# A change to a kernel

A Trainium2 kernel in raw Bass. Each change is traced through the code before it is run; then its result is given, and at the end why.

## The inputs

From the reference program:

~~~python
D_MODEL = 1024
BATCH = 1
SEQ = 128
DEPTH = 2
DEC_BATCH = 1
DEC_SEQ = 128
PAST_LEN = 128
GRID_W = 64
NORM_EPS = 1e-6
MLA_HEADS = 4
MLA_NOPE = 128
MLA_ROPE = 64
MLA_V = 128
Q_LORA = 384
KV_LORA = 256
ROPE_BASE = 10000.0
MLA_SCALE = (MLA_NOPE + MLA_ROPE) ** -0.5
Q_BLOCK = 128
GDN_HEADS = 4
GDN_DK = 64
GDN_DV = 64
GDN_CONV = 3
GDN_CHUNK = 64
RWKV_HEADS = 4
RWKV_N = 64
RWKV_W_LORA = 64
RWKV_A_LORA = 64
RWKV_G_LORA = 128
RWKV_GN_EPS = 64e-5
N_EXPERTS = 64
TOP_K = 8
N_GROUPS = 8
TOPK_GROUPS = 4
D_EXPERT = 256
D_SHARED = 256
ROUTE_SCALE = 2.5
MOE_BLOCK = 128
MLA_W = MLA_HEADS * MLA_V
GDN_QK = GDN_HEADS * GDN_DK
GDN_W = GDN_HEADS * GDN_DV
RWKV_W = RWKV_HEADS * RWKV_N
MIX_W = MLA_W + GDN_W + RWKV_W
GDN_CONV_CH = 2 * GDN_QK + GDN_W
P_MLA = Q_LORA + KV_LORA + MLA_ROPE
P_GDN = GDN_CONV_CH + GDN_W + 4 * GDN_HEADS
P_RWKV = 3 * RWKV_W + 2 * RWKV_W_LORA + 2 * RWKV_A_LORA + RWKV_G_LORA
P_IN = P_MLA + P_GDN + P_RWKV
~~~

The reference program's inputs, by name, type and shape:

~~~text
x_prompt: float32 [1, 128, 1024]
x_sample: float32 [1, 128, 1024]
cache_mla_ckv: float32 [1, 2, 128, 256]
cache_mla_kpe: float32 [1, 2, 128, 64]
state_gdn: float32 [1, 2, 2, 4, 64, 64]
state_rwkv: float32 [1, 2, 2, 4, 64, 64]
c: float32 [1, 1024]
c_ctx: float32 [1024]
ada_w: float32 [2, 1024, 6144]
ada_b: float32 [2, 6144]
norm1: float32 [2, 1024]
w_in: float32 [2, 1024, 2896]
mla_q_norm: float32 [2, 384]
mla_w_uq: float32 [2, 384, 768]
mla_kv_norm: float32 [2, 256]
mla_w_ukv: float32 [2, 256, 1024]
gdn_conv: float32 [2, 3, 768]
gdn_a_log: float32 [2, 2, 4]
gdn_dt_bias: float32 [2, 2, 4]
gdn_norm: float32 [2, 64]
rwkv_mu_prev: float32 [2, 1152]
rwkv_mu_next: float32 [2, 1152]
rwkv_w0: float32 [2, 2, 256]
rwkv_w2: float32 [2, 2, 64, 256]
rwkv_a0: float32 [2, 2, 256]
rwkv_a2: float32 [2, 2, 64, 256]
rwkv_g2: float32 [2, 128, 256]
rwkv_k_k: float32 [2, 256]
rwkv_k_a: float32 [2, 256]
rwkv_r_k: float32 [2, 4, 64]
rwkv_gn_w: float32 [2, 256]
rwkv_gn_b: float32 [2, 256]
w_out: float32 [2, 1024, 1024]
norm2: float32 [2, 1024]
moe_router: float32 [2, 1024, 64]
moe_bias: float32 [2, 64]
moe_w_gu: float32 [2, 64, 1024, 512]
moe_w_down: float32 [2, 64, 256, 1024]
shared_w_gu: float32 [2, 1024, 512]
shared_w_down: float32 [2, 256, 1024]
norm_f: float32 [1024]
~~~

## The kernel

This version passes the check below. Parts that the changes do not touch are left out, as marked.

~~~python
from contextlib import ExitStack
import numpy as np
import concourse.bass as bass
from concourse import mybir
F32 = mybir.dt.float32
I32 = mybir.dt.int32
BF16 = mybir.dt.bfloat16
F32R = mybir.dt.float32r
U32 = mybir.dt.uint32
ALU = mybir.AluOpType
ACT = mybir.ActivationFunctionType
AX = mybir.AxisListType.X
# ... lines 13 to 15 left out
LAYERS = 2
# ... lines 17 to 21 left out
GRID_W = 64
ROPE_BASE = 10000.0
N = 64
GN_EPS = 64e-5
P_MLA = QL + KVL + ROPE
Z_G = P_MLA
Z_GATE = Z_G + 3 * HEADS * N
Z_AB = Z_GATE + HEADS * N
Z_R = Z_AB + 4 * HEADS
Z_K, Z_V = Z_R + 256, Z_R + 512
Z_WD, Z_AD, Z_GD = Z_R + 768, Z_R + 896, Z_R + 1024
P_IN = Z_R + 1152
ZC = 6
ZW = [512] * 5 + [P_IN - 2560]
EXPERTS = 64
FF = 256
ROUTE_SCALE = 2.5
TOP_K = 8
BIG = 1e30
CAP = 64
PAIRS_MAIN = EXPERTS // 2
# ... lines 43 to 49 stand in the diff
TURNED = T + 2 * PARTS
LEVELS = 6
CONV = 384
SHIFTED = [Z_G + CONV * c for c in range(2)] + [Z_R + CONV * c for c in range(3)]
CONSTS = {}
CW = 0
for _n, _w in [("ident", 128), ("ones", 128), ("tri0", 128), ("tri1", 128), ("strict0", 128), ("strict1", 128),
               ("cen0", 128), ("cen1", 128), ("half0", 1), ("half1", 1),
               ("cos", 64), ("sin", 64), ("before", 64), ("iota", 2 * T + CAP), ("index", 64)] + \
              [(f"level{k}", 128) for k in range(LEVELS)] + [("eye", 64), ("far", 128)]:
    CONSTS[_n] = (CW, _w)
    CW += _w
def constants():
    p, f = np.arange(T)[:, None], np.arange(T)[None, :]
    c = {"ident": p == f, "ones": np.ones((T, T)), "tri0": p <= f, "tri1": p >= f, "strict0": p < f,
         "strict1": p > f, "cen0": (p <= f) * 1.0 - (p < T // 2), "cen1": (p >= f) * 1.0 - (p >= T // 2),
         "half0": p < T // 2, "half1": p >= T // 2}
    half = ROPE // 2
    inv = ROPE_BASE ** (-np.arange(0, half, 2) / half)
    ang = np.stack([(p // GRID_W) * inv[None], (p % GRID_W) * inv[None]], 1)
# ... lines 70 to 73 left out
    c["index"] = 1 + np.arange(EXPERTS)[None, :] + 0 * p
    c["before"] = np.broadcast_to((j < i).reshape(1, 64), (T, 64))
# ... lines 76 to 200 left out
def pieces(l):
# ... lines 202 to 207 left out
    return [(w, i % SLOTS) for i, w in enumerate(p)] + [(w, i % 2) for i, w in enumerate(spare)] + \
        [("router", 2), ("shared", 3)]
SLOTS = 4
# ... lines 211 to 217 left out
def parts_used(l, piece):
    la, j, q = piece[1:]
    before = [(a, b) for a in range(LAYERS) for b in range(3) if (a, b) < (la, j)]
    return sum(len(counted(*p)) for p in before) + counted(la, j).index(q) + 1
# ... lines 222 to 229 left out
def ring_before(l, s):
    return ring_pieces(l - 1, s) + 16 * (EXPERTS // SLOTS + PAIRS_MORE * (s < 2)) if l else 0
def ring_pieces(l, s):
    return ring_in_at(l, max(i for i, p in enumerate(PIECES[l]) if p[1] == s))
DOWN_LAYER = [16 * EXPERTS // SLOTS + 16 * PAIRS_MORE * (s < 2) + 16 * (s == 3) for s in range(SLOTS)]
def build(nc, a, consts, outs):
# ... lines 236 to 241 left out
    with ExitStack() as ctx:
        def sb(name, n, parts=128):
            return ctx.enter_context(nc.sbuf_tensor(name, [parts, n], F32))
        def sem(name):
            return ctx.enter_context(nc.semaphore(name))
        ring = [sb(f"ring{s}", 4096) for s in range(SLOTS)]
# ... lines 248 to 254 left out
        SP = sb("small_params", 3088)
        SM = sb("small", 2196)
        YR = ctx.enter_context(nc.sbuf_tensor("y_parts", [128, 2 * D], F32R))
        OHT = ctx.enter_context(nc.sbuf_tensor("onehot_turned", [128, 4 * T], F32R))
        most = ctx.enter_context(nc.sbuf_tensor("more_blocks", [128, 1 + 2 * MORE], I32))
# ... lines 260 to 377 left out
        down = [v3(W1[:, 2048 * s:2048 * s + 2048], 2) for s in range(SLOTS)]
# ... lines 379 to 388 left out
        for name, w in [("chosen", 128), ("pos", 128), ("cnt", 64), ("actT0", 256), ("actT1", 256),
                        ("oh0", 128), ("oh1", 128), ("parts", 64 * PARTS), ("part_f", 128), ("w_terms", 2 * PARTS), ("actT_0", 256), ("actT_1", 256),
                        ("first", 64), ("over", 64), ("scan", 64), ("slot", 64), ("hold", 64),
# ... lines 392 to 411 left out
        ring_in = [sem(f"ring_in{s}") for s in range(SLOTS)]
        down_in = [sem(f"down_in{s}") for s in range(SLOTS)]
# ... lines 414 to 466 left out
        rows_split = sem("rows_split")
        sh_full = sem("shared_gu_full")
        sh_silu = sem("shared_silu")
        sh_act = sem("shared_act")
        sh_turn = sem("shared_act_turned")
        sh_ready = sem("shared_actT_ready")
        sh_y = sem("shared_y_full")
        cnt_ready = sem("counts_ready")
        oh_ready = sem("onehot_ready")
        xT_full = sem("xT_full")
        xT = {"A": sem("xT_ready_a"), "V": sem("xT_ready_v")}
        g_full = sem("gu_full")
        silu_e = sem("pair_silu")
        act_done = sem("pair_act")
        t_full = sem("act_turned")
        t_ready = sem("turned_ready")
        y_full = sem("y_full")
        hi_ready = sem("y_hi_ready")
        lo_ready = sem("y_lo_ready")
        w_full = sem("slot_weights_full")
# ... lines 487 to 493 stand in the diff
        y_out = sem("y_out")
        narrow_turns = sem("narrow_turns")
        block = ctx.enter_context(nc.Block())
        @block.sync
        def _(sp):
            def chunk(ap):
                return ap.rearrange("a (k p) n -> p (a k) n", p=128)
            def pairs(ap):
                return ap.rearrange("a (p k) n -> p (a k) n", p=128)
            def blocks(ap):
                return ap.rearrange("a (h p k) n -> p (a h) k n", h=2, p=128)
            def whole(ap):
                return ap.rearrange("a (h p k) n -> p (a h) (k n)", h=2, p=128)
            c16 = v3(sm["c16"], 2)
            for g, src in enumerate((a["c_ctx"].rearrange("(a n) -> a n", a=1), a["c"])):
                sp.dma_start(c16[:, g, :], src.rearrange("a (p k) -> p (a k)", p=128)).then_inc(c_in, 16)
            for l in range(LAYERS):
                def piece(i, k, n, src):
                    held = held_by(l, i)
                    slot = PIECES[l][i][1]
# ... lines 514 to 535 left out
                for i, (what, _) in enumerate(PIECES[l]):
# ... lines 537 to 541 left out
                    if what[0] == "ada":
                        la, j, q = what[1:]
                        piece(i, 2, 2048, pairs(a["ada_w"][la:la + 1, :, 2048 * j:2048 * j + 2048])[:, 2 * q:2 * q + 2, :])
                        if l == 0 and i == SLOTS - 1:
# ... lines 546 to 556 left out
                    elif what == "router":
                        sp.wait_ge(mixed, l * 2 + 2)
                        piece(i, 2, 4 * EXPERTS, whole(a["moe_router"][l:l + 1, :, :]))
# ... lines 560 to 565 left out
                base = l * PAIRS_LAYER
# ... lines 567 to 570 left out
                def main_pair(p, u, first):
                    for i in range(2):
                        s = 2 * u + i
                        if first:
                            if s < 3:
                                sp.wait_ge(filled, tiles.filled(l, last_tile([w for w, t in PIECES[l] if t == s][-1])))
                            else:
                                sp.wait_ge(sh_full, l * 2 + 2)
                        elif i == 0:
                            sp.wait_ge(g_full, base + p - 1)
                        sp.nop().then_inc(own_step, 1)
                        load_gu(s, l * EXPERTS + 2 * p + i)
                    for i in range(2):
                        s = 2 * u + i
                        if first and s == 3:
                            sp.wait_ge(sh_y, l + 1)
                        elif not first and i == 0:
                            sp.wait_ge(y_full, base + p - 1)
                        sp.nop().then_inc(own_step, 1)
                        load_down(s, l * EXPERTS + 2 * p + i)
                for u in range(2):
                    main_pair(u, u, True)
# ... lines 593 to 595 left out
                with sp.Fori(1, PAIRS_MAIN // 2) as it:
                    for u in range(2):
                        main_pair(2 * it + u, u, False)
                sp.wait_ge(most_ready, l + 1)
                sp.nop().then_inc(own_step, 1)
                more_here = sp.value_load(most[0:1, 0:1], min_val=0, max_val=MORE)
                def more_pair(j, first=False):
                    e = [sp.value_load(most[0:1, bass.ds(2 * j + (1 + s), 1)], min_val=0, max_val=EXPERTS - 1)
                         for s in range(2)]
                    sp.wait_ge(g_full if first else y_full, base + j + (PAIRS_MAIN - first))
                    sp.nop().then_inc(own_step, 1)
                    for s in range(2):
                        load_gu(s, l * EXPERTS + e[s])
                    if first:
                        sp.wait_ge(y_full, base + (PAIRS_MAIN - 1))
                        sp.nop().then_inc(own_step, 1)
                    for s in range(2):
                        load_down(s, l * EXPERTS + e[s])
                def no_more(j, n):
                    sp.wait_ge(y_full, base + j + PAIRS_MAIN)
                    sp.nop().then_inc(own_step, 1)
# ... lines 617 to 634 stand in the diff
                sp.wait_ge(y_ready, g + 1)
                sp.dma_start(dst[0], xo[:, g, :]).then_inc(y_out, 16)
            sp.wait_ge(y_out, 32)
            sp.wait_ge(ckv_out, 32 * LAYERS)
            sp.wait_ge(state_out, 32 * LAYERS)
        @block.tensor
        def _(pe):
            def tile(l, name):
                settled[0] = False
                i = tiles.index[l][name]
                assert i == order[0], name
                order[0] += 1
                if i >= 8:
                    need(l, tiles.order[l][i - 8])
                return P[:, i % 8, :]
            def need(l, name):
                pe.wait_ge(empty[tiles.who[l][name]], tiles.emptied(l, name))
            def turn_narrow(out, src, unit):
                if not settled[0]:
                    pe.nop().then_inc(narrow_turns, 1)
# ... lines 655 to 660 left out
            for l in range(LAYERS):
# ... lines 662 to 1166 left out
                w = v3(piece("router")[:, 0:KD * EXPERTS], KD)
                for g in range(2):
                    b = tile(l, ("route", g))
                    need(l, ("h2", g, 1))
                    for k in range(KD):
                        last = mm(b[:, 0:EXPERTS], hT[:, k, 128 * g:128 * g + 128], w[:, k, :], k == 0, k == KD - 1)
# ... lines 1173 to 1198 left out
                pe.wait_ge(down_in[3], l * DOWN_LAYER[3] + 16)
# ... lines 1200 to 1214 left out
                base = l * PAIRS_LAYER
                turned_oh = v3(P[:, tb, 512 - 2 * TURNED:512], 2)
                def gather(i, n, free=None):
                    pe.wait_ge(oh_ready, n + 1)
                    if free is not None:
                        pe.wait_ge(lo_ready, 2 * free)
                    pe.nop().then_inc(narrow_turns, 1)
                    for k in range(KD):
                        for q, part in enumerate((rows_hi, rows_mid, rows_lo)):
                            for g in range(2):
                                last = pe.matmul(P[:, xy[k // 4], 128 * (k % 4):128 * (k % 4) + 128],
                                                 part[:, g, 128 * k:128 * k + 128], oh[i][:, g, :],
                                                 start=q == 0 and g == 0, stop=q == 2 and g == 1,
                                                 skip_group_check=True)
                    last.then_inc(xT_full, 1)
                def gate_up(i, n, s0, loaded, free=None):
                    for s in range(2):
                        pe.wait_ge(ring_in[s0 + s], loaded[s])
                    for eng in "AV":
                        pe.wait_ge(xT[eng], n + 1)
                    if free is not None:
                        pe.wait_ge(act_done, free)
                    pe.nop().then_inc(narrow_turns, 1)
                    for k in range(KD):
                        for s in range(2):
                            last = pe.matmul(P[64 * s:64 * s + 64, gb, :], xe[i][:, k, 64 * s:64 * s + 64],
                                             v3(ring[s0 + s][:, :], KD)[:, k, :], start=k == 0, stop=k == KD - 1,
                                             skip_group_check=True)
                    last.then_inc(g_full, 1)
                def turn(i, n, free=None):
                    pe.wait_ge(act_done, n + 1)
                    if free is not None:
                        pe.wait_ge(t_ready, free)
                    pe.nop().then_inc(narrow_turns, 1)
                    pe.wait_ge(w_ready, n + 1)
                    for f in range(2):
                        last = pe.transpose(P[:, tb, 128 * f:128 * f + 128], act_[i][:, 128 * f:128 * f + 128], ident)
                    last.then_inc(t_full, 1)
                def turn_onehot(i, n, free=None):
                    pe.wait_ge(oh_ready, n + 1)
                    if free is not None:
                        pe.wait_ge(t_ready, free)
                    pe.nop().then_inc(narrow_turns, 1)
                    for g in range(2):
                        last = mm(turned_oh[:, g, :], oh[i][:, g, :], identw[:, i, g, 0:TURNED], True, True)
                    last.then_inc(w_full, 1)
                def down_proj(i, n, s0, loaded, free=None):
                    for s in range(2):
                        pe.wait_ge(down_in[s0 + s], loaded[s])
                    pe.wait_ge(t_ready, n + 1)
                    if free is not None:
                        for eng in "AV":
                            pe.wait_ge(xT[eng], free)
                    pe.nop().then_inc(narrow_turns, 1)
                    for h in range(2):
                        for f in range(2):
                            for s in range(2):
                                last = pe.matmul(P[64 * s:64 * s + 64, xy[h], :], aeT[i][:, f, 64 * s:64 * s + 64],
# ... lines 1273 to 1301 stand in the diff
                    pe.wait_ge(identb_ready, 1)
                turn_onehot(0, base)
                for u in range(2):
                    main_pair(u, u, 0, first=True)
# ... lines 1306 to 1342 stand in the diff
                return ap[l:l + 1, :].partition_broadcast(128)
            def f(l, name):
                act.wait_ge(filled, tiles.filled(l, name))
                return P[:, tiles.bank(l, name), :]
            def done(ins, name):
                assert tiles.rank[now[0]][name] == cnt[0] + 1 and tiles.who[now[0]][name] == "A", name
                cnt[0] += 1
                ins.then_inc(empty["A"], 1)
            cnt, now = [0], [0]
            c16 = v3(sm["c16"], 2)
            act.dma_start(C[:, 0:128], consts[:, 0:128]).then_inc(ident_in, 16)
            for g, src in enumerate((a["x_prompt"], a["x_sample"])):
                act.dma_start(x[:, g, :], src[0]).then_inc(x_in, 16)
            act.dma_start(bias_rows[0:24, :], a["ada_b"].rearrange("l (m n) -> (l m) n", n=512)).then_inc(adab_in, 16)
            for w, name in enumerate(("norm1", "norm2")):
                act.dma_start(bias_rows[24 + 4 * w:28 + 4 * w, :], a[name].rearrange("l (h n) -> (l h) n", n=512)
                              ).then_inc(adab_in, 16)
            act.wait_ge(zeroed, 1)
            act.activation(sm["rs"][:, 0:1], sm["cT"][:, 4:5], ACT.Silu)
            act.wait_ge(c_in, 32)
# ... lines 1363 to 1366 left out
            for l in range(LAYERS):
# ... lines 1368 to 1625 left out
                def root(first, last, at):
                    act.wait_ge(fin_v, l * 6 + at)
                    nq = sm["nqk"].rearrange("p (g n) -> p g n", g=2)[:, first:last, 0:4]
                    act.activation(nq, nq, ACT.Sqrt).then_inc(fin_a, last - first)
# ... lines 1630 to 1681 left out
                for g in range(2):
                    name = ("route", g)
                    done(act.activation(sm["scores"][:, 64 * g:64 * g + 64], f(l, name)[:, 0:EXPERTS], ACT.Sigmoid), name)
# ... lines 1685 to 1700 left out
                base = l * PAIRS_LAYER
                xy, gb = sh_banks[4:6], tiles.bank(l, ("pos",))
                def x_half(i, n):
                    act.wait_ge(xT_full, n + 1)
                    act.activation(xe[i][:, 0:4, :], v3(P[:, xy[0], :], 4), ACT.Copy).then_inc(xT["A"], 1)
                def silu(i, n):
                    act.wait_ge(g_full, n + 1)
                    act.activation(sg[i], P[:, gb, 0:FF], ACT.Silu).then_inc(silu_e, 1)
                def turned(i, n):
                    act.wait_ge(t_full, n + 1)
                    act.activation(aeT[i], v3(P[:, tb, 0:256], 2), ACT.Copy).then_inc(t_ready, 1)
                turned_oh = v3(P[:, tb, 512 - 2 * TURNED:512], 2)
                def weights(i, n):
                    act.wait_ge(w_full, n + 1)
                    act.activation(ohT[i], turned_oh[:, :, 0:T], ACT.Copy)
                    for s in range(2):
                        half, cols = slice(CAP * s, CAP * s + CAP), slice(T + PARTS * s, T + PARTS * s + PARTS)
                        last = act.activation(v3(moe["w_terms"], 2)[half, :, :], turned_oh[half, :, cols], ACT.Copy,
                                              accum_out=slot_w[half, i:i + 1])
                    act.drain()
                    act.nop().then_inc(w_ready, 1)
                def y_parts(n):
# ... lines 1723 to 1747 stand in the diff
                    weights(0, n)
                    silu(0, n)
                    turned(0, n)
                    y_parts(n)
                def no_more(n):
                    act.drain()
# ... lines 1754 to 1771 stand in the diff
                act.activation(PR[:, 0:D], x[:, g, :], ACT.Square, accum_out=sm["ss"][:, g:g + 1])
                act.drain()
                act.activation(sm["rs"][:, g:g + 1], sm["ss"][:, g:g + 1], ACT.Sqrt, bias=sm["eps"], scale=1.0 / D
                               ).then_inc(rs_ready, 1)
        @block.vector
        def _(dve):
            def f(l, name):
                dve.wait_ge(filled, tiles.filled(l, name))
                return P[:, tiles.bank(l, name), :]
            def done(ins, name):
                assert tiles.rank[now[0]][name] == cnt[0] + 1 and tiles.who[now[0]][name] == "V", name
                cnt[0] += 1
                ins.then_inc(empty["V"], 1)
            def done_both(ins, names):
                for name in names:
                    assert tiles.rank[now[0]][name] == cnt[0] + 1 and tiles.who[now[0]][name] == "V", name
                    cnt[0] += 1
                ins.then_inc(empty["V"], 2)
            def tt(out, p, q, op):
                return dve.tensor_tensor(out, p, q, op)
# ... lines 1792 to 1802 left out
            for l in range(LAYERS):
# ... lines 1804 to 1821 left out
                def take_ada(la, j):
                    name = ("modT", la, j)
                    b = f(l, name)
                    groups = b.rearrange("p (k m h c) -> p m h k c", k=4, m=2, h=2)[:, :, :, :, 0:2]
                    for m in range(2):
                        last = tt(modT[:, la, 2 * j + m, :, :].rearrange("p (h k) g -> p h k g", h=2), groups[:, m, :, :, :],
# ... lines 1828 to 1886 left out
                for blk, g in ((0, 0), (1, None), (2, 1)):
                    if g is None:
# ... lines 1889 to 2187 left out
                def take_pairs(name, g, first, second):
                    for d in range(2):
# ... lines 2190 to 2192 left out
                        for s, (dst, mask) in enumerate(((first, f"strict{d}"), (second, f"tri{d}"))):
# ... lines 2194 to 2278 left out
                for g in range(2):
# ... lines 2280 to 2294 left out
                    tt(w64, w64, cst("before"), ALU.mult)
# ... lines 2296 to 2345 left out
                base = l * PAIRS_LAYER
                sums, xy, gb = sh_banks[0:4], sh_banks[4:6], tiles.bank(l, ("pos",))
                def two(ap):
                    return ap.rearrange("p g (e c) -> p g e c", c=CAP)
                def spread(ap):
                    return ap.rearrange("p g (e a) -> p g e a", a=1).to_broadcast([128, 2, ap.shape[2], CAP])
                def select(i, e):
                    ramp = cst("iota")[:, 0:CAP].rearrange("p (a b c) -> p a b c", a=1, b=1).to_broadcast([128, 2, 2, CAP])
                    tt(two(oh[i]), ramp, spread(pos[:, :, bass.ds(e, 2)]), ALU.is_equal)
                    dve.tensor_copy(identw[:, i, :, T:T + 2 * PARTS], comb_parts[:, :, bass.ds(PARTS * e, 2 * PARTS)])
                    dve.drain()
                    dve.nop().then_inc(oh_ready, 1)
                def x_half(i, n):
                    dve.wait_ge(xT_full, n + 1)
                    dve.tensor_copy(xe[i][:, 4:8, :], v3(P[:, xy[1], :], 4)).then_inc(xT["V"], 1)
                def gated(i, n):
                    dve.wait_ge(w_ready, n + 1)
                    dve.wait_ge(silu_e, n + 1)
                    dve.scalar_tensor_tensor(out=by_chunk(act_[i]), in0=by_chunk_in(P[:, gb, FF:2 * FF]),
                                             scalar=slot_w[:, i:i + 1], in1=by_chunk_in(sg[i]), op0=ALU.mult,
                                             op1=ALU.mult).then_inc(act_done, 1)
                def y_parts(n):
# ... lines 2368 to 2382 stand in the diff
                x_half(0, base)
# ... lines 2384 to 2397 stand in the diff
                        at = dve.value_load(most[0:1, bass.ds(2 * j + (1 + MORE + s), 1)], min_val=0, max_val=NOWHERE)
                        half = slice(CAP * s, CAP * s + CAP)
                        ramp = many(cst("iota")[:, bass.ds(at, CAP)], 2)
                        tt(oh[0][:, :, half], ramp, pos[:, :, bass.ds(e, 1)].to_broadcast([128, 2, CAP]),
                           ALU.is_equal)
                        dve.tensor_copy(identw[:, 0, :, T + PARTS * s:T + PARTS * s + PARTS],
# ... lines 2404 to 2409 stand in the diff
                def no_more(n):
                    dve.drain()
# ... lines 2412 to 2432 stand in the diff
                    dve.drain()
                    tt(x[:, g, :], x[:, g, :], xs[:, g, :], ALU.add)
                    dve.drain()
                    dve.nop().then_inc(x_done, 1)
            dve.wait_ge(normf_in, 16)
            for g in range(2):
                norm(2 * LAYERS, g)
                dve.scalar_tensor_tensor(out=xo[:, g, :], in0=x[:, g, :], scalar=sm["rs"][:, 2 + g:3 + g], in1=normf,
                                         op0=ALU.mult, op1=ALU.mult).then_inc(y_ready, 1)
        @block.gpsimd
        def _(pool):
            pool.memset(sm["eps"], EPS)
            pool.memset(sm["cT"], 0.0).then_inc(zeroed, 1)
            pool.wait_ge(const_in, 16)
            pool.wait_ge(ident_in, 16)
            pool.tensor_copy(identw[:, :, :, 0:T].rearrange("p i g n -> p (i g) n"), many(ident, 4)).then_inc(identb_ready, 1)
            pool.tensor_copy(farb, cst("far"))
            for d in range(2):
                last = pool.tensor_copy(strictb[:, d, :], cst(f"strict{d}"))
            last.then_inc(masks_ready, 1)
            for l in range(LAYERS):
# ... lines 2454 to 2470 left out
                row = {n: moe[n][0:1, :] for n in ("cnt", "first", "over", "scan", "slot", "hold", "hit", "eid", "off",
                                                   "sum")}
                pool.wait_ge(cnt_ready, l + 1)
                pool.nop().then_inc(own_step, 1)
# ... lines 2475 to 2481 left out
                pool.tensor_copy(row["first"], row["over"])
                pool.drain()
                src, dst = row["first"], row["scan"]
                for k in range(6):
                    step = 1 << k
                    pool.tensor_tensor(dst[:, step:], src[:, step:], src[:, 0:EXPERTS - step], ALU.add)
# ... lines 2488 to 2490 left out
                pool.tensor_copy(most[0:1, 0:1], src[:, EXPERTS - 1:EXPERTS])
# ... lines 2492 to 2495 left out
                for c in (1, 2, 3):
# ... lines 2497 to 2501 left out
                    for half in range(2):
                        js = slice(MORE // 2 * half, MORE // 2 * half + MORE // 2)
                        hit = v3(row["hit"], MORE // 2)
                        pool.tensor_tensor(hit, many(row["slot"], MORE // 2),
                                           wide(cst("iota", 1)[:, 1 + js.start:1 + js.stop], EXPERTS), ALU.subtract)
# ... lines 2507 to 2511 left out
                        n = EXPERTS // 2
# ... lines 2513 to 2558 left out
~~~

## The check

Each version is built for the chip and then run in the instruction-level simulator with its race detector on. The run must end, and the outputs must be finite and agree with the reference within bounds. A version can fail by a data race, a semaphore race, a deadlock, NaN or inf, wrong values, a read of memory that it has not written, or a refusal by the build. The simulator fills memory that was never written with NaN and refuses most reads of bytes that still belong to an earlier tile. The race detector takes semaphore waits and drains, with what follows from them, as order. Queue order serves between TensorE's matmuls and transposes, except in the row-tile case below; on another engine it does not order a compute instruction's write after an earlier compute instruction's read, whatever the distance. It also counts as data races, when nothing orders them, two engines on one PSUM bank and 32-partition quadrant, reads included; two matmuls from different row tiles of one tiling mode into one bank and quadrant; and two Pool instructions in which different Q7 cores both read or both write the same 16 partitions, the cores being counted from each operand's start partition. A wait on an engine's compute instruction covers its earlier compute instructions. Most reads of SBUF or PSUM bytes last written under another tensor's name are refused, padding included.

## Change 1, to the kernel above

~~~diff
--- before.py
+++ after.py
@@ -43,7 +43,7 @@
 MORE = TOP_K * 2 * T // CAP
 PAIRS_MORE = MORE // 2
 PAIRS_LAYER = PAIRS_MAIN + PAIRS_MORE
-MORE_STEPS = [(0, 1), (1, 4), (4, PAIRS_MORE)]
+MORE_STEPS = [(1, 4), (4, PAIRS_MORE)]
 NOWHERE = 2 * T
 PARTS = 3
 IDENTW = T + 2 * PARTS + 2
@@ -487,7 +487,7 @@
         w_ready = sem("slot_weights_ready")
         identb_ready = sem("identity_bf16_ready")
         masks_ready = sem("masks_bf16_ready")
-        summed = sem("pairs_summed")
+        summed = [sem(f"pairs_summed{g}") for g in range(2)]
         own_step = sem("own_step")
         normf_in = sem("normf_in")
         y_ready = sem("y_ready")
@@ -617,18 +617,23 @@
                     for s in range(2):
                         sp.nop().then_inc(ring_in[s], 16 * n)
                         sp.nop().then_inc(down_in[s], 16 * n)
-                for j0, j1 in MORE_STEPS:
+                def more_steps(steps):
+                    j0, j1 = steps[0]
                     with sp.If(2 * j0 < more_here):
-                        if j1 == j0 + 1:
-                            more_pair(j0, first=True)
-                        else:
-                            with sp.Fori(j0, j1) as j:
-                                with sp.If(2 * j < more_here):
-                                    more_pair(j)
-                                with sp.Else():
-                                    no_more(j, 1)
+                        with sp.Fori(j0, j1) as j:
+                            with sp.If(2 * j < more_here):
+                                more_pair(j)
+                            with sp.Else():
+                                no_more(j, 1)
+                        if steps[1:]:
+                            more_steps(steps[1:])
                     with sp.Else():
-                        no_more(j0, j1 - j0)
+                        no_more(j0, PAIRS_MORE - j0)
+                with sp.If(0 < more_here):
+                    more_pair(0, first=True)
+                    more_steps(MORE_STEPS)
+                with sp.Else():
+                    no_more(0, PAIRS_MORE)
                 sp.wait_ge(y_full, base + PAIRS_LAYER)
                 sp.nop().then_inc(own_step, 1)
             for g, dst in enumerate((y_prompt, y_sample)):
@@ -1273,29 +1278,31 @@
                                                  down[s0 + s][:, f, 512 * h:512 * h + 512], start=f == 0, stop=f == 1,
                                                  skip_group_check=True)
                     last.then_inc(y_full, 1)
-                def combine(i, n):
+                def combine(i, n, groups=(0, 1), last_of=False):
                     pe.wait_ge(lo_ready, 2 * n + 2)
                     pe.wait_ge(w_ready, n + 1)
                     pe.nop().then_inc(narrow_turns, 1)
-                    for g in range(2):
+                    for g in groups:
                         for h in range(2):
                             for part in (y_hi, y_lo):
                                 last = pe.matmul(P[:, sums[2 * g + h], :], ohT[i][:, g, :], part[:, h, :], start=False,
                                                  stop=True, skip_group_check=True)
-                    return last
-                def main_pair(p, u, it, first=False, final=False):
+                        if last_of:
+                            last.then_inc(summed[g], 1)
+                def main_pair(p, u, it, first=False):
                     n = base + p
                     s0 = 2 * u
                     gate_up(u, n, s0, [ring_pieces(l, s) + 16 * (it + 1) for s in (s0, s0 + 1)], None if first and u == 0 else n)
-                    if not (final and u == 1):
-                        gather(1 - u, n + 1, None if first and u == 0 else n)
+                    gather(1 - u, n + 1, None if first and u == 0 else n)
                     turn(u, n, None if first and u == 0 else n)
                     if not (first and u == 0):
                         combine(1 - u, n - 1)
-                    if not (final and u == 1):
-                        turn_onehot(1 - u, n + 1, n + 1)
-                    down_proj(u, n, s0, [l * DOWN_LAYER[s] + 16 * (it + 1) + 16 * (s == 3) for s in (s0, s0 + 1)],
-                              None if final and u == 1 else n + 2)
+                    turn_onehot(1 - u, n + 1, n + 1)
+                    down_proj(u, n, s0, [l * DOWN_LAYER[s] + 16 * (it + 1) + 16 * (s == 3) for s in (s0, s0 + 1)], n + 2)
+                def end_turn(u, n):
+                    combine(1 - u, n - 1, (0,))
+                    turn(u, n, n)
+                    combine(1 - u, n - 1, (1,))
                 pe.wait_ge(rows_split, l * 2 + 2)
                 gather(0, base)
                 if l == 0:
@@ -1306,37 +1313,69 @@
                 with pe.Fori(1, PAIRS_MAIN // 2 - 1) as it:
                     for u in range(2):
                         main_pair(2 * it + u, u, it)
-                for u in range(2):
-                    main_pair(PAIRS_MAIN - 2 + u, u, PAIRS_MAIN // 2 - 1, final=True)
-                combine(1, base + (PAIRS_MAIN - 1)).then_inc(summed, 1)
+                main_pair(PAIRS_MAIN - 2, 0, PAIRS_MAIN // 2 - 1)
                 pe.wait_ge(most_ready, l + 1)
                 pe.nop().then_inc(own_step, 1)
                 more_here = pe.value_load(most[0:1, 0:1], min_val=0, max_val=MORE)
+                end = base + (PAIRS_MAIN - 1)
+                main_gu = [ring_pieces(l, s) + 16 * (PAIRS_MAIN // 2) for s in range(SLOTS)]
+                main_down = [l * DOWN_LAYER[s] + 16 * (PAIRS_MAIN // 2) + 16 * (s == 3) for s in range(4)]
+                gate_up(1, end, 2, main_gu[2:4], end)
+                def more_gu(j):
+                    return [main_gu[s] + 16 * (j + 1) for s in range(2)]
+                def more_down(j):
+                    return [main_down[s] + 16 * (j + 1) for s in range(2)]
                 def more_pair(j):
                     n = base + j + PAIRS_MAIN
                     gather(0, n, n)
                     turn_onehot(0, n, n)
-                    gate_up(0, n, 0, [ring_pieces(l, s) + 16 * (j + 1) + 16 * EXPERTS // SLOTS
-                                      for s in range(2)], n)
+                    gate_up(0, n, 0, more_gu(j), n)
                     turn(0, n, n)
-                    down_proj(0, n, 0, [l * DOWN_LAYER[s] + 16 * (j + 1) + 16 * EXPERTS // SLOTS
-                                        for s in range(2)])
-                    combine(0, n).then_inc(summed, 1)
+                    down_proj(0, n, 0, more_down(j))
+                    combine(0, n, last_of=True)
                 def no_more(n):
-                    for sm_ in (xT_full, w_full, g_full, t_full, y_full, summed):
+                    for sm_ in (y_full, g_full, xT_full, w_full, t_full):
                         pe.nop().then_inc(sm_, n)
-                for j0, j1 in MORE_STEPS:
+                def none_summed(n):
+                    for g in range(2):
+                        pe.nop().then_inc(summed[g], n)
+                def more_steps(steps, before=None):
+                    j0, j1 = steps[0]
                     with pe.If(2 * j0 < more_here):
-                        if j1 == j0 + 1:
-                            more_pair(j0)
-                        else:
-                            with pe.Fori(j0, j1) as j:
-                                with pe.If(2 * j < more_here):
-                                    more_pair(j)
-                                with pe.Else():
-                                    no_more(1)
+                        if before:
+                            before()
+                        with pe.Fori(j0, j1) as j:
+                            with pe.If(2 * j < more_here):
+                                more_pair(j)
+                            with pe.Else():
+                                no_more(1)
+                                none_summed(1)
+                        if steps[1:]:
+                            more_steps(steps[1:])
                     with pe.Else():
-                        no_more(j1 - j0)
+                        no_more(PAIRS_MORE - j0)
+                        none_summed(PAIRS_MORE - j0)
+                        if before:
+                            before()
+                with pe.If(0 < more_here):
+                    n = end + 1
+                    gather(0, n, end)
+                    turn(1, end, end)
+                    combine(0, end - 1)
+                    turn_onehot(0, n, n)
+                    down_proj(1, end, 2, main_down[2:4], n + 1)
+                    gate_up(0, n, 0, more_gu(0), n)
+                    combine(1, end, (0,), last_of=True)
+                    turn(0, n, n)
+                    combine(1, end, (1,), last_of=True)
+                    down_proj(0, n, 0, more_down(0))
+                    more_steps(MORE_STEPS, lambda: combine(0, end + 1, last_of=True))
+                with pe.Else():
+                    end_turn(1, end)
+                    down_proj(1, end, 2, main_down[2:4])
+                    no_more(PAIRS_MORE)
+                    none_summed(PAIRS_MORE)
+                    combine(1, end, last_of=True)
         @block.scalar
         def _(act):
             def row(ap, l):
@@ -1723,25 +1762,23 @@
                     act.wait_ge(y_full, n + 1)
                     for h in range(2):
                         act.activation(y_hi[:, h, :], P[:, xy[h], :], ACT.Copy).then_inc(hi_ready, 1)
-                def main_pair(p, u, final=False):
+                def main_pair(p, u):
                     n = base + p
                     silu(u, n)
-                    if not (final and u == 1):
-                        x_half(1 - u, n + 1)
+                    x_half(1 - u, n + 1)
                     turned(u, n)
-                    if not (final and u == 1):
-                        weights(1 - u, n + 1)
+                    weights(1 - u, n + 1)
                     y_parts(n)
                 x_half(0, base)
                 weights(0, base)
                 with act.Fori(0, PAIRS_MAIN // 2 - 1) as it:
                     for u in range(2):
                         main_pair(2 * it + u, u)
-                for u in range(2):
-                    main_pair(PAIRS_MAIN - 2 + u, u, final=True)
+                main_pair(PAIRS_MAIN - 2, 0)
                 act.wait_ge(most_ready, l + 1)
                 act.nop().then_inc(own_step, 1)
                 more_here = act.value_load(most[0:1, 0:1], min_val=0, max_val=MORE)
+                end = base + (PAIRS_MAIN - 1)
                 def more_pair(j):
                     n = base + j + PAIRS_MAIN
                     x_half(0, n)
@@ -1754,18 +1791,29 @@
                     for sm_ in (xT["A"], w_ready, silu_e, t_ready):
                         act.nop().then_inc(sm_, n)
                     act.nop().then_inc(hi_ready, 2 * n)
-                for j0, j1 in MORE_STEPS:
+                def more_steps(steps):
+                    j0, j1 = steps[0]
                     with act.If(2 * j0 < more_here):
-                        if j1 == j0 + 1:
-                            more_pair(j0)
-                        else:
-                            with act.Fori(j0, j1) as j:
-                                with act.If(2 * j < more_here):
-                                    more_pair(j)
-                                with act.Else():
-                                    no_more(1)
+                        with act.Fori(j0, j1) as j:
+                            with act.If(2 * j < more_here):
+                                more_pair(j)
+                            with act.Else():
+                                no_more(1)
+                        if steps[1:]:
+                            more_steps(steps[1:])
                     with act.Else():
-                        no_more(j1 - j0)
+                        no_more(PAIRS_MORE - j0)
+                with act.If(0 < more_here):
+                    main_pair(PAIRS_MAIN - 1, 1)
+                    silu(0, end + 1)
+                    turned(0, end + 1)
+                    y_parts(end + 1)
+                    more_steps(MORE_STEPS)
+                with act.Else():
+                    silu(1, end)
+                    turned(1, end)
+                    y_parts(end)
+                    no_more(PAIRS_MORE)
             root_table()
             for g in range(2):
                 act.wait_ge(x_done, 2 * LAYERS + (g + 1))
@@ -2368,15 +2416,13 @@
                     for h in range(2):
                         dve.wait_ge(hi_ready, 2 * n + (h + 1))
                         tt(y_lo[:, h, :], P[:, xy[h], :], y_hi[:, h, :], ALU.subtract).then_inc(lo_ready, 1)
-                def main_pair(p, u, final=False):
+                def main_pair(p, u):
                     n = base + p
                     gated(u, n)
-                    if not (final and u == 1):
-                        x_half(1 - u, n + 1)
-                    if not final:
-                        dve.wait_ge(t_full, n + 1)
-                        dve.nop().then_inc(own_step, 1)
-                        select(u, 2 * p + 4)
+                    x_half(1 - u, n + 1)
+                    dve.wait_ge(t_full, n + 1)
+                    dve.nop().then_inc(own_step, 1)
+                    select(u, 2 * p + 4)
                     y_parts(n)
                 select(0, 0)
                 select(1, 2)
@@ -2384,14 +2430,13 @@
                 with dve.Fori(0, PAIRS_MAIN // 2 - 1) as it:
                     for u in range(2):
                         main_pair(2 * it + u, u)
-                for u in range(2):
-                    main_pair(PAIRS_MAIN - 2 + u, u, final=True)
+                end = base + (PAIRS_MAIN - 1)
+                gated(0, end - 1)
+                x_half(1, end)
                 dve.wait_ge(most_ready, l + 1)
                 dve.nop().then_inc(own_step, 1)
                 more_here = dve.value_load(most[0:1, 0:1], min_val=0, max_val=MORE)
-                def more_pair(j):
-                    n = base + j + PAIRS_MAIN
-                    dve.wait_ge(t_full, n)
+                def select_more(j):
                     dve.nop().then_inc(own_step, 1)
                     for s in range(2):
                         e = dve.value_load(most[0:1, bass.ds(2 * j + (1 + s), 1)], min_val=0, max_val=EXPERTS - 1)
@@ -2404,6 +2449,10 @@
                                         comb_parts[:, :, bass.ds(PARTS * e, PARTS)])
                     dve.drain()
                     dve.nop().then_inc(oh_ready, 1)
+                def more_pair(j):
+                    n = base + j + PAIRS_MAIN
+                    dve.wait_ge(t_full, n)
+                    select_more(j)
                     x_half(0, n)
                     gated(0, n)
                     y_parts(n)
@@ -2412,21 +2461,36 @@
                     for sm_ in (oh_ready, xT["V"], act_done):
                         dve.nop().then_inc(sm_, n)
                     dve.nop().then_inc(lo_ready, 2 * n)
-                for j0, j1 in MORE_STEPS:
+                def more_steps(steps):
+                    j0, j1 = steps[0]
                     with dve.If(2 * j0 < more_here):
-                        if j1 == j0 + 1:
-                            more_pair(j0)
-                        else:
-                            with dve.Fori(j0, j1) as j:
-                                with dve.If(2 * j < more_here):
-                                    more_pair(j)
-                                with dve.Else():
-                                    no_more(1)
+                        with dve.Fori(j0, j1) as j:
+                            with dve.If(2 * j < more_here):
+                                more_pair(j)
+                            with dve.Else():
+                                no_more(1)
+                        if steps[1:]:
+                            more_steps(steps[1:])
                     with dve.Else():
-                        no_more(j1 - j0)
-                dve.wait_ge(summed, (l + 1) * (1 + PAIRS_MORE))
-                dve.nop().then_inc(own_step, 1)
-                for g in range(2):
+                        no_more(PAIRS_MORE - j0)
+                with dve.If(0 < more_here):
+                    dve.wait_ge(t_full, end)
+                    select_more(0)
+                    y_parts(end - 1)
+                    gated(1, end)
+                    x_half(0, end + 1)
+                    y_parts(end)
+                    gated(0, end + 1)
+                    y_parts(end + 1)
+                    more_steps(MORE_STEPS)
+                with dve.Else():
+                    y_parts(end - 1)
+                    gated(1, end)
+                    y_parts(end)
+                    no_more(PAIRS_MORE)
+                for g in range(2):
+                    dve.wait_ge(summed[g], (l + 1) * (1 + PAIRS_MORE))
+                    dve.nop().then_inc(own_step, 1)
                     for h in range(2):
                         cols = slice(512 * h, 512 * h + 512)
                         tt(xs[:, g, cols], P[:, sums[2 * g + h], :], gateB[:, g, cols], ALU.mult)
~~~

### Trace

1. Hunks in order.
   - `MORE_STEPS` loses (0,1).
   - `summed` becomes two semaphores.
   - SP: pair 0 moves into an outer If, with nested `more_steps` (`ring_in`, `down_in`).
   - PE: `combine` takes groups and increments `summed[g]`; `end_turn` is new. The last main pair is split and interleaved with more-pair 0, `no_more` is reordered, and `none_summed` is new (banks `sums`, `xy`, `gb`, `tb`).
   - ACT and DVE: matching branches. `select_more` is split out. The final sum waits per group.

2. Constants. MORE = 8·2·128/64 = 32, PAIRS_MORE = 16, PAIRS_LAYER = 48. With l=0 and base=0, `end` = 31 and the first extra pair is 32.
   - Nested steps: the first pair gives 1, (1,4) gives 3 and (4,16) gives 12, total 16.
   - The Else branches give `no_more(PAIRS_MORE - j0)`, that is 15 or 12, and the outer Else gives 16.
   - Every path on every engine adds 16, so the totals agree.

3. Are the DMA targets changed? `main_gu` adds 16·16 and `more_gu(j)` adds 16(j+1). The old form had `16 * EXPERTS // SLOTS` = 256, the same number. `main_down` carries the same `16 * (s == 3)`, and only slots 0 and 1 are used for extra pairs. The values are unchanged.

4. Main loop end on PE. `main_pair(30, 0, 15)` runs gate_up 30, gather 31, turn 30, combine 29, turn_onehot 31 and down_proj 30 with free 32. The last waits for both `xT` to reach 32. ACT's `main_pair(30,0)` and DVE's `x_half(1, end)` supply it. `gate_up(1, 31, ..., end)` then waits `act_done` >= 31, supplied by `gated(0, end - 1)`.

5. Could the If branch deadlock?
   - gather 32 needs `oh_ready` 33 from `select_more(0)`, which waits `t_full` >= 31 (turn 30, issued earlier). It also needs `lo_ready` 62 from DVE `y_parts(30)`, fed by down_proj 30.
   - turn 31 needs gated 31, whose `w_ready` 32 follows turn_onehot 31.
   - turn_onehot 32 needs `t_ready` 32. ACT reaches `turned(1,31)` after `x_half(0,32)`, whose gather is already issued.
   - down_proj 31 needs `xT` 33. DVE runs `x_half(0,32)` after gated 31.
   - gate_up 32 needs the ring loads. SP `more_pair(0, first=True)` waits `g_full` >= 31, already met.
   - combine 31 needs `lo_ready` 64. ACT runs y_parts 31 after `weights(0,32)`, and turn_onehot 32 is issued earlier.
   - turn 32 needs gated 32, after DVE y_parts 31 and ACT silu 32.

   No cycle appears.

6. Is any buffer overwritten early in that branch?
   - `select_more` writes `oh[0]` after `t_full` 31. Turn 30 comes after gather 30 and turn_onehot 30 in the PE queue.
   - `ohT[0]` is rewritten after `w_full` 33, and combine 30 precedes turn_onehot 32.
   - `y_hi` is rewritten by ACT after `act.wait_ge(y_full, n + 1)` with n=32. Both halves of combine 31 precede down_proj 32.
   - `gb`: gate_up 32 waits `act_done` 32.
   - `sg[0]`: silu 32 follows `g_full` 33, hence gated 31 and gated 30.
   - `tb`: turn 32 waits `w_ready` 33 and `t_ready` 32, so ACT has finished reading.

   All close on these waits.

7. `summed[g]`. With extra pairs: combine 31 gives 1, combine 32 gives 1, and the rest give 15, total 17. Without: 16 + 1. DVE waits `(l + 1) * (1 + PAIRS_MORE)` = 17 per layer, so every increment is needed. `none_summed` before the last combine cannot release DVE early. DVE reads `sums[2g]` and `sums[2g+1]` only, and those belong to group g.

8. PE `no_more` has no drain: `for sm_ in (y_full, g_full, xT_full, w_full, t_full): pe.nop().then_inc(sm_, n)`. ACT and DVE start theirs with `act.drain()` and `dve.drain()`. In the old code PE came here after `combine(...)`, whose `pe.wait_ge(lo_ready, 2 * n + 2)` implies that ACT had already met the pair's `y_full`. All five semaphores had therefore been observed before the nops.

9. Now the outer Else: `end_turn(1, end)`, then `down_proj(1, end, 2, main_down[2:4])`, whose last matmul carries `last.then_inc(y_full, 1)`, then `no_more(PAIRS_MORE)`. The first nop adds 16 to `y_full`. No wait stands between that matmul and the nop. Before them `y_full` is 31. ACT sits in `y_parts(31)` at `act.wait_ge(y_full, n + 1)`, value 32. The matmul's increment gives 32; the nop alone gives 47.

   Is the nop ordered behind the matmul's completion? The Trainium skill's PSUM page says that a nop is a sequencer instruction which waits only for earlier work to be dispatched, so its increment can fire with the matmul in flight. Two different increments can therefore meet ACT's wait. If the nop meets it, ACT reads `P[:, xy[h], :]` while PE writes it.

10. The other four semaphores there: down_proj waits `t_ready` 32. That follows `t_full` 32, and through gated, silu and weights also `g_full`, `xT_full` and `w_full`. Those nops are ordered; only `y_full` is exposed.

11. The inner Else of the first `more_steps` is the same. `down_proj(0, n, 0, more_down(0))` is followed by If(2 < more_here); its Else runs `no_more(15)` and only later `before()`, which holds the `lo_ready` wait. ACT `y_parts(32)` waits 33 while `y_full` stands at 32 before the two increments. Where more_here >= 3, `before()` comes first and its `lo_ready` wait orders the later nops; in the Fori, `more_pair` also ends in combine. So the fault runs for 0 to 2 extra blocks in either layer. The routed data that decide this are not printed.

12. SP: in its outer Else, `no_more(0, PAIRS_MORE)` waits `y_full` >= 32 and can likewise be met by the nop. Its later `sp.wait_ge(y_full, base + PAIRS_LAYER)` needs all 48 and is sound. The check's statement that a wait on an engine's compute instruction covers its earlier compute instructions could order the data reads where the matmul's increment meets the wait. It does not remove the second increment that can satisfy the wait.

13. Weighing: counts, buffers and liveness hold. The one fault is the undrained `y_full` nop issued directly behind down_proj, where the old order had the `lo_ready` wait between them. It is met on ACT's wait for pair 31 or 32. The PSUM read race would be its consequence, so the semaphore comes first. The doubt is whether the routing reaches three extra blocks in both layers, or whether the simulator keeps nops behind matmuls. The forecast is a semaphore race.

Verdict before the run: it fails with a semaphore race (chance of passing: 36 in 100).

### Result

The version failed with a semaphore race.

~~~text
SemaphoreRace: PE (I-4450) increments semaphore 186:y_full from 33 to 48 and is not ordered after SP (I-455)'s wait for it >= 33, which can be met by PE (I-4138) (incremented it to 33) and also by this update: on hardware the wait may pass after either.
~~~

## Trying a fix

Step 11 found it: PE (I-4138) is `down_proj` of pair 32, (I-4450) the undrained `no_more(15)` nop, 33 to 48. SP's wait is `no_more(1, 15)`. The nop must follow the counted increment; waits there and in step 9's Else keep the new order.

~~~diff
--- before.py
+++ after.py
@@ -1354,4 +1354,5 @@
                             more_steps(steps[1:])
                     with pe.Else():
+                        pe.wait_ge(y_full, base + PAIRS_MAIN + j0)
                         no_more(PAIRS_MORE - j0)
                         none_summed(PAIRS_MORE - j0)
@@ -1374,4 +1375,5 @@
                     end_turn(1, end)
                     down_proj(1, end, 2, main_down[2:4])
+                    pe.wait_ge(y_full, base + PAIRS_MAIN)
                     no_more(PAIRS_MORE)
                     none_summed(PAIRS_MORE)
~~~

In layer 0 PE waits for 32 or 33, or 36 after the first loop, each reached by increments already issued, so neither wait can deadlock. The first nop in `no_more` adds to `y_full` and stands behind the wait, hence behind every increment that ACT and SP count. Totals stay 48 and 17. The remaining risks are how the detector treats a wait on an engine's own semaphore, and a second fault in the interleaved extra pair that this message hid. Chance of passing: 80 in 100.

The patched version passed the check.

The run confirms that ordering the first nop behind the pair's matmul removes the race; it does not test the two waits apart, and the patched version was not run on a chip. This is a cure, and `no_more` still precedes the last `combine`. That `combine` waits on `lo_ready`, which follows `down_proj` in any case, so the added wait holds back only the nops. The wait for 36 is redundant, since `combine` already waited on `lo_ready`. A `pe.drain()` at the head of `no_more` is another place, untried.

## Why change 1 failed

The deciding rule is the checker's: an increment that a wait did not count is safe if it is ordered after the wait, or after the increments that the wait counted. The Trainium skill's PSUM page says why queue order gives neither: a nop waits only for earlier work to be dispatched. Before the change the `lo_ready` wait in `combine` protected these lines.

A chip could be harmed too (not run): ACT's `y_parts(32)` could read `P[:, xy[h], :]` during PE's write, a bank collision by that page.

The trace in hindsight. The forecast was right, by the right cause. Steps 9 and 11 decided it. Step 13 is too narrow in "It is met on ACT's wait for pair 31 or 32": that wait is exposed, but the reported one is SP's wait for the same count. Step 12 examined SP's `no_more` wait only in the outer Else, missing the inner one that fired. The counts 16, 17, 256 and 47 recompute. The result settles the doubts of steps 11 and 13: layer 0 has one or two extra blocks, since layer 1 would show 81, and the checker does not keep the nop behind the matmul. The patched version passed, so no second fault was hidden on the paths that the run took.

To carry over. When a bulk semaphore nop for skipped work is moved ahead of a wait, list every engine's wait on that semaphore that does not count the nop, and check that the nop is still ordered after that wait or after the increments which it counts. Queue order behind an engine-attached increment is not enough.
